# A change to a kernel

A Trainium2 kernel in raw Bass. Each change is traced through the code before it is run; then its result is given, and at the end why.

## The inputs

From the reference program:

~~~python
D_MODEL = 1024
BATCH = 1
SEQ = 256
DEPTH = 1
HEAD_DIM = 64
ROPE_DIM = HEAD_DIM // 4
ROPE_THETA = 500000.0
Q_BLOCK = 128
EPS = 1e-6
NEG_INF = -1e30
FORCED_SCORE = 1e6
NSA_HEADS = 8
NSA_KV_HEADS = 2
NSA_GROUP = NSA_HEADS // NSA_KV_HEADS
CMP_LEN = 32
CMP_STRIDE = 16
CMP_HIDDEN = 128
SLC_BLOCK = 64
SLC_TOPN = 8
WINDOW = 512
DSA_HEADS = 8
KV_LORA = 128
NOPE_DIM = HEAD_DIM - ROPE_DIM
IDX_HEADS = 8
IDX_DIM = 64
IDX_TOPK_MAX = 256
D_FF = ((8 * D_MODEL + 3 * 256 - 1) // (3 * 256)) * 256
IN_SPLITS = (NSA_HEADS * HEAD_DIM,) + (NSA_KV_HEADS * HEAD_DIM,) * 6 + (
    3 * NSA_HEADS, DSA_HEADS * HEAD_DIM, KV_LORA, ROPE_DIM, IDX_HEADS * IDX_DIM, IDX_DIM, IDX_HEADS)
IN_WIDTH = sum(IN_SPLITS)
GRID_W = 64
CTX_LEN = 256
CHUNK = 64
GLA_HEADS = 4
GLA_DK = 64
GLA_DV = 128
GLA_GATE_RANK = 16
GLA_GATE_TAU = 16.0
RET_HEADS = 4
RET_DK = 128
RET_DV = 128
RET_GAMMA_EXP0 = 5
ROPE_BASE = 10000.0
N_EXPERTS = 16
EC_CAPACITY_FACTOR = 2
EXPERT_FF = 1408
N_ADA = 6
def setup_inputs(seed=0):
    out = dict(first_inputs(seed))
    for name, value in second_inputs(seed + 1).items():
        if name != "x":
            out[name + "_2"] = value
    return out
def setup_inputs(seed=0):
    import zlib
    import numpy as np
    out = dict(_drawn_inputs(seed))
    spreads = {}
    factors = {'g_post_mix': 2.863,
     'g_post_ffn': 3.322,
     'cmp_pe': 2.953,
     'cmp_b1': 8.0,
     'cmp_b2': 8.0,
     'g_kv_norm': 3.778,
     'norm1_w_2': 5.189,
     'gla_gate_b_2': 5.672,
     'gla_norm_w_2': 8.0,
     'ret_norm_w_2': 8.0,
     'norm2_w_2': 5.898}
    for name, (base, spread) in spreads.items():
        noise = np.random.default_rng([zlib.crc32(name.encode()), seed]).standard_normal(out[name].shape)
        drawn = base * np.exp(spread * noise) if base else spread * noise
        out[name] = jnp.asarray(drawn.astype(out[name].dtype))
    for name, factor in factors.items():
        out[name] = (out[name] * factor).astype(out[name].dtype)
    return out
~~~

## The kernel

This version passes the check below. Parts that the changes do not touch are left out, as marked.

~~~python
import math
import numpy as np
import concourse.bass as bass
from concourse import mybir
from contextlib import ExitStack
F32 = mybir.dt.float32
U32 = mybir.dt.uint32
R32 = mybir.dt.float32r
ALU = mybir.AluOpType
ACT = mybir.ActivationFunctionType
AX = mybir.AxisListType
# ... lines 12 to 21 stand in the diff
Z_COLS = (1024, 1056)
# ... lines 23 to 27 left out
    for g, (_, w) in enumerate(groups):
# ... lines 29 to 32 left out
DENSE = {"in1": (G_IN1, 8), "out1": (G_OUT, 8), "gu": (G_GU, 8), "dn": (G_OUT, 22), "in2": (G_IN2, 8), "out2": (G_OUT, 8)}
PLAN = {k: dense_plan(*v) for k, v in DENSE.items()}
PLAN_CTX = dense_plan(G_CTX, 8)
def weave(done, counts, needs, main, turns):
    out = []
    while any(done[k] < counts[k] for k in main):
        for k in turns:
            if done[k] < counts[k] and all(done[a] >= n for a, n in needs.get((k, done[k]), ())):
                out.append(k)
                done[k] += 1
    return out
def schedules():
    n = {"p": 3, "f": 40, "0": 18, "1": 18, "i": 24, "d": 7, "c": 14}
    done = dict.fromkeys(n, 0)
    att = weave(done, n, {}, "p", "fp")
    needs = {}
# ... lines 49 to 54 left out
    att += "f" * (n["f"] - done["f"])
    n = {"u": 8, "n": 5}
# ... lines 57 to 67 stand in the diff
def const_table():
# ... lines 69 to 99 left out
    al, bl = a % 64, b % 64
# ... lines 101 to 110 left out
    tt = np.stack([p, p + 128], axis=1)
# ... lines 112 to 117 left out
        at, parts = 0, []
# ... lines 119 to 130 left out
PO = {}
_at = 0
for _n, _w in PCOLS:
    PO[_n] = (_at, _w)
# ... lines 135 to 149 left out
    def sig(self, name, *index):
        engine, lane, *event = name.split()
        key = f"{engine}_{lane}"
        if key not in self.sems:
            self.sems[key] = self.make(f"s_{key}")
        n = self.count[key] = self.count.get(key, 0) + 1
        if event:
            if self.dry:
                assert (name, *index) not in self.value, (name, index)
                self.value[(name, *index)] = n
            assert self.value[(name, *index)] == n, (name, index)
        self.latest[engine] = (self.sems[key], n)
        return self.sems[key], 1
    def at(self, name, *index):
        if self.dry:
            return None, 0
        engine, lane, _ = name.split()
        return self.sems[f"{engine}_{lane}"], self.value[(name, *index)]
# ... lines 168 to 172 left out
    def wait_ge(self, s, v):
        if s is not None and self.met.get(id(s), 0) < v:
            self.met[id(s)] = v
            self.e.wait_ge(s, v)
class Dry:
    def then_inc(self, s, n):
        return self
    def wait_ge(self, s, v):
        pass
# ... lines 182 to 189 left out
def build(nc, D, out, coff):
    ctx = ExitStack()
    with ctx:
# ... lines 193 to 197 left out
        sig, at, prev = book.sig, book.at, book.prev
        ncst = D["consts"].shape[1]
        CT = sb("CT", ncst)
        PT = sb("PT", NPAR)
# ... lines 202 to 207 left out
        ring = sb("ring", NRING)
        arena = sb("arena", ARENA)
        PS = ctx.enter_context(nc.psum_tensor("PS", [128, 8, 512], F32))
        PSF = PS[:, :, :].rearrange("p b n -> p (b n)")
        Xv = X[:, :].rearrange("p (t d) -> p t d", t=2)
        top = [0]
        places = {}
        def al(n):
            o = top[0]
            top[0] += n
            assert top[0] <= ARENA, (top[0], ARENA)
            v = arena[:, o:o + n]
            places[id(v)] = (v, arenaR[:, o:o + n])
            return v
        def rnd(v):
            return places[id(v)][1]
        def two(v):
            return v.rearrange("p (t d) -> p t d", t=2)
        mods2, mc2, affs2, lg = al(2048), al(64), al(48), al(8)
# ... lines 227 to 232 left out
        top[0] = at_start
        pr = al(2 * 2544)
# ... lines 235 to 237 left out
        top[0] = top_pr
        QT, DQT, IQT = al(1024), al(1024), al(1024)
# ... lines 240 to 251 left out
        top[0] = at_start
        Y1, s21, st2 = al(2048), al(8), al(4)
        Y1v = two(Y1)
        top[0] = top_pr
        HH2, gq = al(2048), al(1024)
        SG, SR = arena[:, ARENA - 2048:ARENA - 1024], arena[:, ARENA - 1024:ARENA]
        top[0] = base
        GU, th = al(22 * 256), al(512)
# ... lines 260 to 266 left out
        top[0] = base_c
        Y2, s22, GUH = al(2048), al(8), al(5632)
        Y2v = two(Y2)
        top[0] = bottom2
        hT2 = al(2048)
# ... lines 272 to 274 left out
        junk3, st3 = al(2048), al(4)
        top[0] = base2
        pj = al(2 * 3616)
        pjv = two(pj)
        pjg = al(1024)
        GW2, GBr2 = pjg[:, 0:512], pjg[:, 512:1024]
        OG, OR = pjv[:, :, 512:1024], pjv[:, :, 1568:2080]
# ... lines 282 to 295 stand in the diff
        top[0] = base2
        junkf, st4, YE, AF, s4, AT, m8, MK, RKN = al(2048), al(4), al(4096), al(32), al(8), al(256), al(8), al(32), al(32)
# ... lines 298 to 301 left out
        def C(name, lo=0, hi=None):
            late, o, w = coff[name]
            return (CT2 if late else CT)[:, o + lo:o + (w if hi is None else hi)]
        def PR(name, lo=0, hi=None):
            o, w = PO[name]
# ... lines 307 to 312 stand in the diff
        sinA = C("sinA").rearrange("p (t c) -> p t c", t=2).unsqueeze(2)
        once = {k: sem(f"s_{k}") for k in ("c1", "x", "consts", "par", "ga1m", "ga1f", "ga2m", "ga2f", "b2v", "x2", "gqm", "gqf",
                                           "ctx", "gw", "rlog", "gateb", "consts2", "gw2", "gateb2", "gnorm", "fin", "out")}
        def loaded(name):
            return once[name], 16
# ... lines 318 to 321 left out
        SRC, ORDER = {}, []
# ... lines 323 to 325 left out
        def want_ada(n):
            u = n % 24
            want("ada", n, (D["w_ada"] if n < 24 else D["w_ada_2"])[u], SLOT)
        def want_dense(S, i):
            g, k0, kk = PLAN[S][i]
            n = kk * DENSE[S][0][g][1]
            want(S, i, D["w_" + S][i][:, 0:n], n)
        n_ada = 0
        for n_ada in range(8):
# ... lines 335 to 338 left out
        n_ada = 8
# ... lines 340 to 353 left out
        for k in FFN:
# ... lines 355 to 360 left out
                want("ctx", i, D["w_ctx"][i][:, 0:n], n)
# ... lines 362 to 374 stand in the diff
        for grp in range(4):
            for x, (f0, fw) in enumerate(THIRD):
# ... lines 377 to 381 left out
        for S in PLAN:
            for i in range(len(PLAN[S])):
                HIGH[S, i] = len(HIGH)
# ... lines 385 to 395 stand in the diff
            BEFORE[k] = [holder[x] for x in range(s, s + m) if holder[x] is not None]
            for x in range(s, s + m):
                holder[x] = k
        def slot(name, i):
            s, n = PLACE[name, i]
            w = SRC[name, i][1]
            return Slot(ring[:, s * SLOT:s * SLOT + w], ringR[:, s * SLOT:s * SLOT + w], (s_ring[s], 16 * n))
        def high(S, i):
            o = (NRAW + HIGH[S, i] % NHIGH) * SLOT
# ... lines 405 to 410 stand in the diff
                return at("pe cmp mm", i)
# ... lines 412 to 416 left out
        def out_ready(S, g, t):
            last = max(i for i, x in enumerate(PLAN[S]) if x[0] == g)
# ... lines 419 to 424 stand in the diff
            cact, parts = (cact1, ada_parts) if n < 24 else (cact2, ada_parts) if n < 32 else (cact3, ada_parts3)
            return cact.rearrange("p (k m) -> p k m", k=8), parts[:, 256 * (n % 2):256 * (n % 2) + 256]
# ... lines 427 to 433 left out
        def tensor(e):
            w = Waits(e)
            mm = e.matmul
# ... lines 437 to 468 stand in the diff
                    b = banks[k // 2 % len(banks)]
                    w.wait_ge(*at(f"v {S} x0"))
                    w.wait_ge(*at(f"a {S} x1"))
                    for f in free(k):
                        w.wait_ge(*f)
                    for j in (k, k + 1):
                        for t in range(2):
                            i = tr(PS[:, b, 256 * (j % 2) + 128 * t:256 * (j % 2) + 128 * t + 128], two(junk)[:, t, 128 * j:128 * j + 128])
                    i.then_inc(*sig(f"pe {S} tr", k))
                    yield
            def dense(S, xh, xl, bank, free):
                groups, nk = DENSE[S]
                for n, (g, k0, kk) in enumerate(PLAN[S]):
                    wc = groups[g][1]
# ... lines 483 to 730 left out
                def free(g, t):
                    return [at("v nf h", 6), at("a nf h", 4)] if g < 2 else [at("v gu gn", g - 2, t)]
                d = dense("gu", tile(rnd(HH3)), tile(rnd(hT)), lambda g, t: 2 * (g % 2) + t, free)
# ... lines 734 to 740 left out
            def context():
# ... lines 742 to 776 left out
                L, KW = two(CX[:, 0:1024]), CX[:, 1024:2048].rearrange("p (d t n) -> p d t n", d=2, t=2)
# ... lines 778 to 821 left out
            lanes = {"g": ffn(), "c": context()}
            for k in FFN:
# ... lines 824 to 871 stand in the diff
# ... lines 872 to 884 left out
                for d in range(2):
                    for t in range(2):
                        w.wait_ge(*at("v gla ke", 7))
                        w.wait_ge(*at("a gla qs", 7))
                        if d:
                            w.wait_ge(*at("v gla pm", 0, t))
                        for h in range(4):
# ... lines 892 to 899 stand in the diff
                        for d in range(2):
                            w.wait_ge(*at("v gla pm", 1, 1))
                            i = mm(PS[:, 4 + t, 128 * h:128 * h + 128], PM[d][:, 512 * t + 128 * h:512 * t + 128 * h + 128],
                                   pjv[:, t, 512 + 128 * h:640 + 128 * h], start=first, stop=False, skip_group_check=True)
                            first = False
# ... lines 905 to 922 left out
                for k in range(4):
# ... lines 924 to 929 left out
                    if k % 2:
                        i.then_inc(*sig("pe gla ot", k // 2))
# ... lines 932 to 937 stand in the diff
                    for k in range(4):
# ... lines 939 to 946 stand in the diff
                            i.then_inc(*sig("pe ret tr", n, k // 2))
                yield
                for h in range(4):
# ... lines 950 to 958 left out
                    w.wait_ge(*at("v ret pr", h))
# ... lines 960 to 965 stand in the diff
                            mm(PS[:, b, 0:128], p[:, 256 * j + 128 * t:256 * j + 128 * t + 128], pjv[:, j, 2592 + 128 * h:2720 + 128 * h], start=j == 0, stop=j == 1)
                        mm(PS[:, b, 128:384], RQT[:, 256 * h + 128 * t:256 * h + 128 * t + 128], SR[:, 256 * h:256 * h + 256], start=True, stop=True).then_inc(*sig("pe ret o", h, t))
                    yield
                yield
                for k in range(4):
# ... lines 971 to 976 left out
# ... lines 977 to 988 stand in the diff
                pass
# ... lines 990 to 1082 left out
        def vector(e):
            w = Waits(e)
            tt, ts, cp = e.tensor_tensor, e.tensor_scalar, e.tensor_copy
            def stt(o, a, s, b, o0, o1):
                return e.scalar_tensor_tensor(out=o, in0=a, scalar=s, in1=b, op0=o0, op1=o1)
            def chain():
                w.wait_ge(*prev("v"))
            def silu(name, cols, cact, th):
                ov = cact.rearrange("p (k m) -> p k m", k=8)
                m = 32 // len(cols)
                for n, c in enumerate(cols):
                    t8 = th[:, 8 * n:8 * n + 8]
                    w.wait_ge(*at(f"a {name} th", n))
                    stt(t8, t8, 1.0, PR(c), ALU.add, ALU.mult).then_inc(*sig(f"v {name} th", n))
                    chain()
# ... lines 1098 to 1121 stand in the diff
                stt(dst[:, 0:8], mv[:, base_ + 8:base_ + 16, which], 1.0, g, ALU.add, ALU.mult)
                cp(dst[:, 8:16], mv[:, base_:base_ + 8, which]).then_inc(*sig(f"v {S} affine"))
            def norm(S, src, junk, st, banks, aff, dst):
# ... lines 1125 to 1138 left out
            def halves(S, j, hi, lo):
                chain()
                cp(hi, lo[0]).then_inc(*sig(f"v {S} xh", j))
                chain()
                tt(lo[1], lo[0], hi, ALU.subtract).then_inc(*sig(f"v {S} xl", j))
            def pieces(x, o):
                return x[:, o:o + 512], rnd(x)[:, o:o + 512]
            def low(S, n):
                if n < len(PLAN[S]):
                    s = slot(S, n)
                    w.wait_ge(*s.ready)
                    w.wait_ge(*at(f"a {S} hi", n))
                    tt(s.viewr, s.view, high(S, n), ALU.subtract).then_inc(*sig(f"v {S} lo", n))
            def group_end(S, n):
                g, k0, kk = PLAN[S][n]
                return g if k0 + kk == DENSE[S][1] else None
# ... lines 1155 to 1487 left out
            def log_sigmoid(S, dst, x, u):
                chain()
                stt(u, x, -1.0, x, ALU.mult, ALU.max).then_inc(*sig(f"v {S} abs"))
                w.wait_ge(*at(f"a {S} ln"))
                return stt(dst, x, 0.0, u, ALU.min, ALU.subtract)
# ... lines 1493 to 1575 left out
            for t in range(2):
                post("dn", t, Y2v, s22, mods[:, 1024:2048])
# ... lines 1578 to 1584 stand in the diff
            chain()
            for j in range(4):
                cp(rnd(HH4)[:, 512 * j:512 * j + 512], hT2[:, 512 * j:512 * j + 512]).then_inc(*sig("v in2 xh", j))
            w.wait_ge(*at("pe in2 z"))
            chain()
            for j in range(4):
# ... lines 1591 to 1603 stand in the diff
                w.wait_ge(*at("g ret gate", n))
                for t in range(2):
                    for h in range(4):
                        o = O[:, t, 128 * h:128 * h + 128]
# ... lines 1608 to 1633 stand in the diff
                    for t in range(2):
                        w.wait_ge(*at("a gla kn", n))
                        tt(KN[:, d, t, :], EK[n % 2][:, 0:256], pjv[:, t, 256:512], ALU.mult).then_inc(*sig("v gla kn", n))
# ... lines 1637 to 1690 left out
                cp(hT2[:, 0:512], PS[:, 0, :]).then_inc(*sig("v gla ot"))
                yield
            def retention():
# ... lines 1694 to 1704 stand in the diff
                        tt(tv[:, 0], x1, cb, ALU.mult)
# ... lines 1706 to 1739 left out
                for t in range(2):
# ... lines 1741 to 1744 left out
                    ts(sv[:, 0, t, :], sv[:, 0, t, :], 1.0 / 128, None, ALU.mult).then_inc(*sig("v ret"))
                    chain()
                    tt(o4, o4, sv[:, 0, t, :].unsqueeze(2).broadcast_to([128, 4, 128]), ALU.subtract).then_inc(*sig("v ret mean", t))
# ... lines 1748 to 1765 stand in the diff
                w.wait_ge(*out_ready("out2", 1, t))
# ... lines 1767 to 1841 left out
        def scalar(e):
# ... lines 1843 to 1846 left out
            def chain():
                w.wait_ge(*prev("a"))
# ... lines 1849 to 1860 stand in the diff
            def norm(S, src, junk, st, banks, aff, dst, free=()):
# ... lines 1862 to 1868 left out
                for k in range(0, 8, 2):
                    if k % 4 == 0:
# ... lines 1871 to 1874 left out
                        else:
                            for j in (k, k + 1):
                                i = act(dst[:, 256 * j:256 * j + 256], PS[:, b, 256 * (j % 2):256 * (j % 2) + 256], ACT.Identity,
                                        scale=aff[:, j:j + 1], bias=aff[:, 8 + j:9 + j])
                            i.then_inc(*sig(f"a {S} h", k))
                    yield
            def top_half(S, n):
                if n < len(PLAN[S]):
                    s = slot(S, n)
                    w.wait_ge(*s.ready)
                    if high_before[S, n] is not None:
                        w.wait_ge(*used(*high_before[S, n]))
                    act(high(S, n), s.view, ACT.Copy).then_inc(*sig(f"a {S} hi", n))
            def group_end(S, n):
                g, k0, kk = PLAN[S][n]
                return g if k0 + kk == DENSE[S][1] else None
# ... lines 1891 to 2061 left out
            def log_sigmoid(S, u):
                w.wait_ge(*at(f"v {S} abs"))
                act(u, u, ACT.Exp, scale=-1.0).then_inc(*sig(f"a {S} exp"))
                chain()
                act(u, u, ACT.Ln, bias=1.0).then_inc(*sig(f"a {S} ln"))
            def context():
# ... lines 2068 to 2093 left out
                KW = CX[:, 1024:2048].rearrange("p (d t n) -> p d t n", d=2, t=2)
# ... lines 2095 to 2112 left out
            lanes = {"g": ffn(), "c": context()}
# ... lines 2114 to 2127 left out
            w.wait_ge(*at("v ctx pre", 1))
# ... lines 2129 to 2149 stand in the diff
                    w.wait_ge(*ready[t])
                    for h in range(4):
                        chain()
# ... lines 2153 to 2165 stand in the diff
                for d in range(2):
# ... lines 2167 to 2187 left out
                yield
# ... lines 2189 to 2199 stand in the diff
                for h in range(4):
                    act(DM[:, 512 * h:512 * h + 512], C("Rm"), ACT.Exp, scale=lg[:, 4 + h:5 + h])
                    act(TH[:, 512 * h:512 * h + 512], C("Rp"), ACT.Exp, scale=lg[:, h:h + 1]).then_inc(*sig("a ret dm", h))
                yield
                yield
# ... lines 2205 to 2212 stand in the diff
                        w.wait_ge(*at("v ret ga"))
                        act(GAr, GAr, ACT.Exp).then_inc(*sig("a ret ga"))
                    yield
                    yield
                    yield
# ... lines 2218 to 2231 stand in the diff
            for t in range(2):
# ... lines 2233 to 2260 left out
        def gpsimd(e):
            w = Waits(e)
            def chain():
                w.wait_ge(*prev("g"))
# ... lines 2265 to 2289 left out
            for h in range(4):
                dm, t_ = DM[:, 512 * h:512 * h + 512], TH[:, 512 * h:512 * h + 512]
                w.wait_ge(*at("a ret dm", h))
                e.tensor_tensor(dm, dm, t_, ALU.mult).then_inc(*sig("g ret"))
# ... lines 2294 to 2299 stand in the diff
                    th_, gg = TH[:, 512 * (2 * n + t):512 * (2 * n + t) + 512], pjv[:, t, c0:c0 + 512]
                    w.wait_ge(*at("a ret th", n, t))
                    e.tensor_scalar(th_, th_, 0.5, 0.5, ALU.mult, ALU.add).then_inc(*sig("g ret"))
                    chain()
                    e.tensor_tensor(gg, gg, th_, ALU.mult).then_inc(*sig("g ret"))
# ... lines 2305 to 2314 stand in the diff
            w.wait_ge(*at("a nr sq", 1))
# ... lines 2316 to 2319 left out
        def sync(e):
            w = Waits(e)
            for k in ORDER:
                s, _ = PLACE[k]
# ... lines 2324 to 2354 left out
        c0, n = groups[g]
# ... lines 2356 to 2361 left out
    I = {k: np.asarray(v) for k, v in I.items()}
# ... lines 2363 to 2374 left out
    gate, up = I["w_gate_up"][0][:, 0:2816], I["w_gate_up"][0][:, 2816:]
    gu = [x[:, f:f + 256] for f in range(0, 2816, 256) for x in (gate, up)]
# ... lines 2377 to 2436 left out
~~~

## The check

Each version is built for the chip and then run in the instruction-level simulator with its race detector on. The run must end, and the outputs must be finite and agree with the reference within bounds. A version can fail by a data race, a semaphore race, a deadlock, NaN or inf, wrong values, a read of memory that it has not written, or a refusal by the build. The simulator fills memory that was never written with NaN and refuses most reads of bytes that still belong to an earlier tile.

## Change 1, to the kernel above

~~~diff
--- before.py
+++ after.py
@@ -12,10 +12,11 @@
 SLOT = 2048
 NRAW = 9
 NHIGH = 3
+KEPT = 4
 EPS = 1e-6
 NEG = -1e30
 G_IN1 = [(0, 512), (512, 512), (1024, 512), (1536, 512), (2048, 496)]
-G_IN2 = [(0, 512), (512, 512), (1056, 512), (1568, 512), (2080, 512), (2592, 512), (3104, 512)]
+G_IN2 = [(0, 512), (1568, 512), (2080, 512), (512, 512), (2592, 512), (3104, 512), (1056, 512)]
 G_CTX = [(256, 256), (512, 512), (2080, 512), (2592, 512)]
 G_GU = [(512 * g, 512) for g in range(11)]
 G_OUT = [(0, 512), (512, 512)]
@@ -57,11 +58,10 @@
     nf = list("un") + ["u"] * 7 + ["n"] * 4
     n = {"g": 23, "c": 22}
     ffn = weave(dict.fromkeys(n, 0), n, {}, "gc", "gc")
-    n2 = list("un") + ["u"] * 9 + ["n"] * 4
-    n = {"f": 22, "g": 17, "r": 17}
-    done = dict.fromkeys(n, 0)
-    gla = weave(done, n, {}, "gr", "fgr")
-    gla += "f" * (n["f"] - done["f"])
+    n2 = list("uuunuuuunnnn") + ["u"] * 10
+    n = {"w": 14, "g": 16, "r": 17, "t": 2}
+    needs = {("g", 1): [("w", 3)], ("g", 10): [("w", 9)], ("r", 0): [("w", 6)], ("r", 5): [("w", 11)], ("t", 0): [("w", 12)], ("t", 1): [("w", 14)]}
+    gla = weave(dict.fromkeys(n, 0), n, needs, "wgrt", "wgrt")
     return att, nf, ffn, n2, gla
 ATT, NF, FFN, N2, GLA = schedules()
 LATE = ("Mf", "Mb", "mskf", "mskb", "Rp", "Rm", "cosR", "sinR", "H4")
@@ -282,14 +282,16 @@
         after_pj = top[0]
         HH4 = al(2048)
         top[0] = after_pj
-        RQT, RKT = al(1024), al(1024)
+        top[0] = after_pj + 2048
         SGN = [al(32), al(32)]
         KEf = al(2048)
         Lf, QEf, QS, GAr = al(1024), al(1024), al(64), al(16)
         GZx = al(256)
         assert top[0] <= ARENA - 2048
-        scr = ring[:, NRAW * SLOT:(NRAW + NHIGH) * SLOT]
-        TH, DM, tmpG, gn = scr[:, 0:2048], scr[:, 2048:4096], scr[:, 4096:5120], scr[:, 5120:6144]
+        scr = ring[:, KEPT * SLOT:NRAW * SLOT]
+        TH, DM, RQT, RKT = scr[:, 0:2048], scr[:, 2048:4096], scr[:, 4096:5120], scr[:, 5120:6144]
+        gqT, gkT, PM1, tmpG = scr[:, 6144:6656], scr[:, 6656:7168], scr[:, 7168:8192], scr[:, 8192:9216]
+        EK = [scr[:, 9216:9728], scr[:, 9728:10240]]
         top[0] = after_pj + 2048
         Y3, HH5, HH6 = al(2048), al(1024), al(1024)
         Y3v = two(Y3)
@@ -307,6 +309,7 @@
             return PT[:, o + lo:o + (w if hi is None else hi)]
         ada_parts3, cact3, th3 = PR("wuk"), PR("wuv", 0, 256), PR("wuv", 256, 272)
         GWc, GBrc = PR("wuk"), PR("wuv")
+        gn = PT[:, PO["wuk"][0]:PO["wuk"][0] + 1024]
         GZW = PR("wz").rearrange("p (k n) -> p k n", k=8)
         ident = C("ident")
         cosA = C("cosA").rearrange("p (t c) -> p t c", t=2).unsqueeze(2)
@@ -362,13 +365,13 @@
             seen[k] += 1
         for i in range(len(PLAN["dn"])):
             want_dense("dn", i)
-        for j in range(5):
+        for j in range(16):
             want_ada(n_ada + j)
-        n_ada += 5
-        for i in range(len(PLAN["in2"])):
+            if j in (2, 4):
+                want_dense("in2", j // 2 - 1)
+        first_in2 = len(ORDER)
+        for i in range(2, len(PLAN["in2"])):
             want_dense("in2", i)
-        for j in range(11):
-            want_ada(n_ada + j)
         for i in range(len(PLAN["out2"])):
             want_dense("out2", i)
         first_moe = len(ORDER)
@@ -385,11 +388,18 @@
         high_before = {}
         for (S, i), j in HIGH.items():
             high_before[S, i] = next((k for k, v in HIGH.items() if v == j - NHIGH), None)
+        turn = {k: n + (20 if k in (("in2", 0), ("in2", 1)) else 0) for n, k in enumerate(ORDER)}
         PLACE, BEFORE, uses, holder = {}, {}, [0] * (NRAW + NHIGH), [None] * (NRAW + NHIGH)
         for k, j in HIGH.items():
             holder[NRAW + j % NHIGH] = k
         for n, k in enumerate(ORDER):
-            s = n % NRAW if n < first_moe else 2 * ((n - first_moe + (first_moe % NRAW + 1) // 2) % ((NRAW + NHIGH) // 2))
+            if n == first_moe:
+                for x in range(KEPT, NRAW):
+                    holder[x] = ("mixer", None)
+            if n < first_moe:
+                s = min(range(NRAW if n < first_in2 else KEPT), key=lambda x: -1 if holder[x] is None else turn[holder[x]])
+            else:
+                s = (4, 6, 2, 0, 8, 10)[(n - first_moe) % 6]
             m = 1 if n < first_moe else 2
             uses[s] += 1
             PLACE[k] = (s, uses[s])
@@ -405,6 +415,8 @@
             g, k0, kk = PLAN[S][i]
             return ringR[:, o:o + kk * DENSE[S][0][g][1]]
         def used(name, i):
+            if name == "mixer":
+                return at("pe ret ot", 1)
             if name == "ada":
                 return at("pe ada mm", i)
             if name == "w1c":
@@ -419,6 +431,8 @@
             return at(f"pe {S} slot", last) if t else at(f"pe {S} t0", g)
         def tile(x):
             return lambda k, t: x[:, 256 * k + 128 * t:256 * k + 128 * t + 128]
+        def ada_bank(n):
+            return 6 if n > 31 and n % 2 == 0 else 7
         def ada_names(n):
             return ("ada1", "ba1", mc, mods) if n < 24 else ("ada2" if n < 32 else "ada3", "ba2", mc2, mods2)
         def ada_bufs(n):
@@ -437,32 +451,43 @@
             def tr(o, i):
                 k = i.shape[0]
                 return e.transpose(o, i, ident[0:k, 0:k])
-            def ada(n):
+            def ada_mm(n):
                 name = ada_names(n)[0]
-                cact, part = ada_bufs(n)
-                s = slot("ada", n)
+                cact, _ = ada_bufs(n)
+                s, b = slot("ada", n), ada_bank(n)
                 wv = s.view.rearrange("p (k n) -> p k n", k=8)
                 w.wait_ge(*s.ready)
                 w.wait_ge(*at(f"v {name} cact"))
                 if n:
-                    w.wait_ge(*at("v ada out", n - 1))
+                    w.wait_ge(*at("v ada out", n - 1 if n < 33 else n - 2))
                 for k in range(8):
                     j = k % 4
-                    i = mm(PS[32 * j:32 * j + 32, 7, 0:256], cact[:, k, :], wv[:, k, :], start=k < 4, stop=k >= 4, tile_position=(0, 32 * j))
+                    i = mm(PS[32 * j:32 * j + 32, b, 0:256], cact[:, k, :], wv[:, k, :], start=k < 4, stop=k >= 4, tile_position=(0, 32 * j))
                 i.then_inc(*sig("pe ada mm", n))
-                yield
+            def ada_out(n):
+                _, part = ada_bufs(n)
+                b = ada_bank(n)
                 w.wait_ge(*loaded("consts"))
                 w.wait_ge(*at("a ada acc", n))
                 if ada_row(n) is not None:
-                    i = mm(PS[:, 7, 256:512], C("selb"), part, start=True, stop=True)
+                    i = mm(PS[:, b, 256:512], C("selb"), part, start=True, stop=True)
                 else:
                     for c in range(2):
-                        i = mm(PS[:, 7, 256 + 2 * c:258 + 2 * c], part[:, 128 * c:128 * c + 128], C("selc"), start=True, stop=True)
+                        i = mm(PS[:, b, 256 + 2 * c:258 + 2 * c], part[:, 128 * c:128 * c + 128], C("selc"), start=True, stop=True)
                 i.then_inc(*sig("pe ada out", n))
-                yield
             def adas(first, last):
                 for n in range(first, last):
-                    yield from ada(n)
+                    ada_mm(n)
+                    yield
+                    ada_out(n)
+                    yield
+            def adas_ahead(first, last):
+                for n in range(first, last + 1):
+                    if n < last:
+                        ada_mm(n)
+                    if n > first:
+                        ada_out(n - 1)
+                    yield
             def norm(S, junk, banks, free):
                 yield
                 for k in range(0, 8, 2):
@@ -824,48 +849,49 @@
                 next(lanes[k])
             for _ in dense("dn", tile(rnd(GUH)), tile(rnd(GU)), lambda g, t: 2 * t + g, lambda g, t: [at("v gu gn", 10, 0), at("v gu gn", 10, 1)]):
                 pass
-            lanes = {"u": adas(32, 37), "n": norm("n2", junk3, (4, 5, 6), lambda k: [at("a gu gt", 10), at("a ctx sr", 3), at("v ctx sr", 2)] if k < 6 else [at("a n2 h", 0)])}
+            lanes = {"u": adas_ahead(32, 48), "n": norm("n2", junk3, (4, 5), lambda k: [at("a gu gt", 10), at("a ctx sr", 3), at("v ctx sr", 2)] if k < 4 else [at("a n2 h", 0) if k == 4 else at("v n2 h", 2)])}
             for k in N2:
                 next(lanes[k])
             w.wait_ge(*at("v n2 h", 6))
             w.wait_ge(*at("a n2 h", 4))
+            w.wait_ge(*at("v ada out", 46))
             for k in range(8):
                 i = mm(PS[0:32, 6, 0:256], GZW[:, k, :], hT2[:, 256 * k:256 * k + 256], start=k == 0, stop=k == 7)
             i.then_inc(*sig("pe in2 z"))
-            for _ in dense("in2", tile(rnd(HH4)), tile(rnd(hT2)), lambda g, t: 2 * (g % 2) + t,
-                           lambda g, t: [at("v dn y", 0), at("v dn y", 1)] if g < 2 else [at("v in2 ev" if t else "a in2 ev", g - 2)]):
-                pass
+            def w_in2():
+                def free(g, t):
+                    if g:
+                        return [at("v in2 ev" if t else "a in2 ev", g - 1)]
+                    return [at("v ada out", 47) if t else at("v dn y", 1)]
+                yield from dense("in2", tile(rnd(HH4)), tile(rnd(hT2)), lambda g, t: 7 if t else 2, free)
             def gla():
-                gqT, gkT = hT2[:, 0:512], hT2[:, 512:1024]
+                w.wait_ge(*loaded("gw2"))
+                w.wait_ge(*at("v in2 z"))
+                w.wait_ge(*at("v dn y", 1))
+                for t in range(2):
+                    mm(PS[:, t, :], GZx[0:32, 128 * t:128 * t + 128], GW2[0:32, :], start=True, stop=True).then_inc(*sig("pe gla pre", t))
+                yield
                 w.wait_ge(*loaded("consts2"))
                 w.wait_ge(*at("a in2 ev", 0))
                 w.wait_ge(*at("v in2 ev", 0))
-                w.wait_ge(*at("a in2 ev", 6))
-                w.wait_ge(*at("v in2 ev", 6))
+                w.wait_ge(*at("v gla pre", 1))
                 for n, c0 in enumerate((0, 256)):
                     for k in range(2):
                         for t in range(2):
                             i = tr(PS[:, n, 256 * k + 128 * t:256 * k + 128 * t + 128], pjv[:, t, c0 + 128 * k:c0 + 128 * k + 128])
                     i.then_inc(*sig("pe gla qk", n))
                 yield
-                yield
-                w.wait_ge(*loaded("gw2"))
-                w.wait_ge(*at("v in2 z"))
-                for t in range(2):
-                    w.wait_ge(*at("v gla gq"))
-                    w.wait_ge(*at("a gla gk"))
-                    mm(PS[:, t, :], GZx[0:32, 128 * t:128 * t + 128], GW2[0:32, :], start=True, stop=True).then_inc(*sig("pe gla pre", t))
-                yield
                 L = two(Lf)
                 KN = pjv[:, :, 0:512].rearrange("p t (d n) -> p d t n", d=2)
                 KE = KEf.rearrange("p (d h t) -> p d h t", d=2, h=4)
                 QE = QEf.rearrange("p (d c t) -> p d c t", d=2, c=2)
-                PM = [Lf, hT2[:, 0:1024]]
+                PM = [Lf, PM1]
                 n = 0
                 for d in range(2):
                     M = C("Mf") if d == 0 else C("Mb")
                     for t in range(2):
                         w.wait_ge(*at("v gla L"))
+                        w.wait_ge(*(at("a gla gk") if n else at("v gla gq")))
                         if n > 1:
                             w.wait_ge(*at("a gla kn", n - 2))
                         mm(PS[:, n % 2, 0:256], M, L[:, t, 256 * d:256 * d + 256], start=True, stop=True).then_inc(*sig("pe gla kn", n))
@@ -892,8 +918,8 @@
                             i = mm(PS[:, t, 128 * h:128 * h + 128], KE[:, d, h, 128 * t:128 * t + 128], QE[:, d, h // 2, 128 * t:128 * t + 128], start=True, stop=True)
                         i.then_inc(*sig("pe gla sc", d, t))
                     yield
-                w.wait_ge(*at("v n2 h", 6))
-                w.wait_ge(*at("a n2 h", 4))
+                w.wait_ge(*at("a in2 ev", 3))
+                w.wait_ge(*at("v in2 ev", 3))
                 for t in range(2):
                     first = True
                     for h in range(4):
@@ -932,6 +958,8 @@
                 yield
             def retention():
                 yield
+                w.wait_ge(*at("v dn y", 1))
+                w.wait_ge(*at("v in2 z"))
                 yield
                 for n, c0 in enumerate((1568, 2080)):
                     w.wait_ge(*at("v ret ro", 1, 1))
@@ -939,8 +967,6 @@
                         b = 3 if k < 2 else 6
                         if n and k % 2 == 0:
                             w.wait_ge(*(at("v ret tr", 0) if k == 0 else at("a ret tr", 0)))
-                        elif k % 2 == 0:
-                            w.wait_ge(*(at("v in2 z") if k else at("v in2 ev", 5)))
                         for t in range(2):
                             i = tr(PS[:, b, 256 * (k % 2) + 128 * t:256 * (k % 2) + 128 * t + 128], pjv[:, t, c0 + 128 * k:c0 + 128 * k + 128])
                         if k % 2:
@@ -960,6 +986,8 @@
                     p = pjv[:, h % 2, 2080:2592]
                     for t in range(2):
                         b = 6 if t else 3
+                        w.wait_ge(*at("a in2 ev", 4))
+                        w.wait_ge(*at("v in2 ev", 4))
                         if h and t:
                             w.wait_ge(*at("v ret o", h - 1, 1))
                         for j in range(2):
@@ -977,12 +1005,14 @@
                     if k % 2:
                         i.then_inc(*sig("pe ret ot", k // 2))
                 yield
-            lanes = {"f": adas(37, 48), "g": gla(), "r": retention()}
+            def gate_tanh():
+                yield
+                yield
+            lanes = {"w": w_in2(), "g": gla(), "r": retention(), "t": gate_tanh()}
             for k in GLA:
                 next(lanes[k])
             hh2 = [tile(rnd(HH5)), tile(rnd(HH6))]
-            ll2 = [tile(rnd(hT2)), tile(rnd(RKT))]
-            for _ in dense("out2", lambda k, t: hh2[k // 4](k % 4, t), lambda k, t: ll2[k // 4](k % 4, t), lambda g, t: 2 * t + g,
+            for _ in dense("out2", lambda k, t: hh2[k // 4](k % 4, t), tile(rnd(hT2)), lambda g, t: 2 * t + g,
                            lambda g, t: [at("v gla ot"), at("a gla ot"), at("v ret ot"), at("a ret ot")]):
                 pass
             for _ in norm("nr", junkf, (4, 5, 6, 7), lambda k: [at("v ada out", 47)]):
@@ -1098,24 +1128,32 @@
                     i = ts(ov[:, :, n * m:n * m + m], t8.unsqueeze(2).broadcast_to([128, 8, m]), 0.5, None, ALU.mult)
                     i.then_inc(*sig(*((f"v {name} cact",) if n == len(cols) - 1 else (f"v {name} part", n))))
             def ada(n):
+                yield
+                ada_out(n)
+                yield
+            def ada_out(n):
                 _, bias, mcol, mrow = ada_names(n)
-                yield
+                b = ada_bank(n)
                 w.wait_ge(*at("pe ada out", n))
                 r = ada_row(n)
                 if r is not None:
                     w.wait_ge(*loaded(("ga1m", "ga1f") [r.start // 1024] if n < 24 else ("ga2m", "ga2f")[r.start // 1024]))
-                    i = tt(mrow[:, r], PS[:, 7, 256:512], mrow[:, r], ALU.add)
+                    i = tt(mrow[:, r], PS[:, b, 256:512], mrow[:, r], ALU.add)
                 else:
                     w.wait_ge(*loaded("c1" if n < 24 else "par"))
                     for z in range(2):
                         c = 2 * (n % 24) + z
                         m = 2 * (c if c < 16 else c - 8)
-                        i = ts(mcol[:, m:m + 2], PS[:, 7, 256 + 2 * z:258 + 2 * z], PR(bias, c, c + 1), None, ALU.add)
+                        i = ts(mcol[:, m:m + 2], PS[:, b, 256 + 2 * z:258 + 2 * z], PR(bias, c, c + 1), None, ALU.add)
                 i.then_inc(*sig("v ada out", n))
-                yield
             def adas(first, last):
                 for n in range(first, last):
                     yield from ada(n)
+            def adas_ahead(first, last):
+                for n in range(first, last + 1):
+                    if n > first:
+                        ada_out(n - 1)
+                    yield
             def affine(S, mcol, base_, which, g, dst):
                 mv = mcol.rearrange("p (n c) -> p n c", c=2)
                 chain()
@@ -1578,7 +1616,7 @@
             silu("ada3", ("c2", "cx"), cact3, th3)
             low("in2", 0)
             low("in2", 1)
-            lanes = {"u": adas(32, 37), "n": norm("n2", Xv, junk3, st3, (4, 5, 6), affs2[:, 0:16], hT2)}
+            lanes = {"u": adas_ahead(32, 48), "n": norm("n2", Xv, junk3, st3, (4, 5), affs2[:, 0:16], hT2)}
             for k in N2:
                 next(lanes[k])
             w.wait_ge(*at("a n2 h", 4))
@@ -1591,13 +1629,18 @@
                 c = slice(512 * j, 512 * j + 512)
                 tt(rnd(hT2)[:, c], hT2[:, c], rnd(HH4)[:, c], ALU.subtract).then_inc(*sig("v in2 xl", j))
             cp(GZx[0:32, :], PS[0:32, 6, 0:256]).then_inc(*sig("v in2 z"))
-            for n in range(len(PLAN["in2"])):
-                low("in2", n + 2)
-                g = group_end("in2", n)
-                if g is not None:
-                    c0, wc = G_IN2[g]
-                    w.wait_ge(*out_ready("in2", g, 1))
-                    cp(pjv[:, 1, c0:c0 + wc], PS[:, 2 * (g % 2) + 1, 0:wc]).then_inc(*sig("v in2 ev", g))
+            def w_in2():
+                for n in range(len(PLAN["in2"])):
+                    low("in2", n + 2)
+                    g = group_end("in2", n)
+                    if g is not None:
+                        c0, wc = G_IN2[g]
+                        w.wait_ge(*out_ready("in2", g, 1))
+                        cp(pjv[:, 1, c0:c0 + wc], PS[:, 7, 0:wc]).then_inc(*sig("v in2 ev", g))
+                    if n == 13:
+                        low("out2", 0)
+                        low("out2", 1)
+                    yield
             def head_norm(S, n, O, c0):
                 sv = SGN[n].rearrange("p (a t h) -> p a t h", a=4, t=2)
                 w.wait_ge(*at(f"g {S} rs"))
@@ -1608,26 +1651,23 @@
                         i = stt(o, o, sv[:, 2, t, h:h + 1], pjv[:, t, c0 + 128 * h:c0 + 128 * h + 128], ALU.mult, ALU.mult)
                 i.then_inc(*sig(f"v {S} hn"))
             def gla():
-                gqT, gkT = hT2[:, 0:512], hT2[:, 512:1024]
-                EK = [hT2[:, 1024:1536], hT2[:, 1536:2048]]
+                L = two(Lf)
+                w.wait_ge(*loaded("gateb2"))
+                for t in range(2):
+                    w.wait_ge(*at("pe gla pre", t))
+                    tt(L[:, t, :], PS[:, t, :], GBr2, ALU.add).then_inc(*sig("v gla pre", t))
+                log_sigmoid("glag", Lf, Lf, QEf).then_inc(*sig("v gla"))
+                chain()
+                ts(Lf, Lf, 1.0 / 16.0, None, ALU.mult).then_inc(*sig("v gla L"))
+                yield
                 w.wait_ge(*loaded("consts2"))
                 w.wait_ge(*at("pe gla qk", 0))
                 cp(gqT, PS[:, 0, :]).then_inc(*sig("v gla gq"))
                 yield
-                yield
-                L = two(Lf)
-                w.wait_ge(*loaded("gateb2"))
-                for t in range(2):
-                    w.wait_ge(*at("pe gla pre", t))
-                    tt(L[:, t, :], PS[:, t, :], GBr2, ALU.add).then_inc(*sig("v gla pre", t))
-                log_sigmoid("glag", Lf, Lf, QEf).then_inc(*sig("v gla"))
-                chain()
-                ts(Lf, Lf, 1.0 / 16.0, None, ALU.mult).then_inc(*sig("v gla L"))
-                yield
                 KE = KEf.rearrange("p (d h t) -> p d h t", d=2, h=4)
                 QE = QEf.rearrange("p (d c t) -> p d c t", d=2, c=2)
                 KN = pjv[:, :, 0:512].rearrange("p t (d n) -> p d t n", d=2)
-                PM = [Lf, hT2[:, 0:1024]]
+                PM = [Lf, PM1]
                 QSv = QS.rearrange("p (d c n) -> p d c n", d=2, c=2)[:, :, :, 0:8]
                 n = 0
                 for d in range(2):
@@ -1694,11 +1734,11 @@
                 cosR = C("cosR").rearrange("p (t c) -> p t c", t=2)
                 sinR = C("sinR").rearrange("p (t c) -> p t c", t=2)
                 w.wait_ge(*loaded("consts2"))
-                w.wait_ge(*at("a in2 ev", 6))
-                for t in range(2):
-                    for n, (c0, tmp) in enumerate(((1568, RKT), (2080, tmpG))):
+                w.wait_ge(*at("a in2 ev", 2))
+                for t in range(2):
+                    for n, c0 in enumerate((1568, 2080)):
                         x = pjv[:, t, c0:c0 + 512].rearrange("p (h d) -> p h d", h=4)
-                        tv = tmp.rearrange("p (f h c) -> p f h c", f=4, h=4)
+                        tv = tmpG.rearrange("p (f h c) -> p f h c", f=4, h=4)
                         cb, sbn = (v[:, t].unsqueeze(1).broadcast_to([128, 4, 64]) for v in (cosR, sinR))
                         x1, x2 = x[:, :, 0:64], x[:, :, 64:128]
                         chain()
@@ -1748,18 +1788,18 @@
                 yield
                 head_norm("ret", 1, OR, 3104)
                 w.wait_ge(*at("pe ret ot", 0))
-                cp(RKT[:, 0:512], PS[:, 3, :]).then_inc(*sig("v ret ot"))
-                yield
-            lanes = {"f": adas(37, 48), "g": gla(), "r": retention()}
+                cp(hT2[:, 1024:1536], PS[:, 3, :]).then_inc(*sig("v ret ot"))
+                yield
+            def gate_tanh():
+                yield
+                yield
+            lanes = {"w": w_in2(), "g": gla(), "r": retention(), "t": gate_tanh()}
             for k in GLA:
                 next(lanes[k])
             affine("nr", mc2, 16, 0, PR("n2"), affs2[:, 16:32])
-            low("out2", 0)
-            low("out2", 1)
             for j in range(4):
                 w.wait_ge(*at("a gla ot" if j < 2 else "a ret ot"))
-                x = pieces(hT2, 512 * j) if j < 2 else pieces(RKT, 512 * j - 1024)
-                halves("out2", j, rnd(HH5 if j < 2 else HH6)[:, 512 * (j % 2):512 * (j % 2) + 512], x)
+                halves("out2", j, rnd(HH5 if j < 2 else HH6)[:, 512 * (j % 2):512 * (j % 2) + 512], pieces(hT2, 512 * j))
             for n in range(4):
                 low("out2", n + 2)
             for t in range(2):
@@ -1849,12 +1889,19 @@
             def silu(name, cols, th):
                 for n, c in enumerate(cols):
                     act(th[:, 8 * n:8 * n + 8], PR(c), ACT.Tanh, scale=0.5).then_inc(*sig(f"a {name} th", n))
-            def ada(n):
+            def ada_acc(n):
                 _, part = ada_bufs(n)
                 w.wait_ge(*at("pe ada mm", n))
-                act(part, PS[:, 7, 0:256], ACT.Copy).then_inc(*sig("a ada acc", n))
-                yield
-                yield
+                act(part, PS[:, ada_bank(n), 0:256], ACT.Copy).then_inc(*sig("a ada acc", n))
+            def ada(n):
+                ada_acc(n)
+                yield
+                yield
+            def adas_ahead(first, last):
+                for n in range(first, last + 1):
+                    if n < last:
+                        ada_acc(n)
+                    yield
             def adas(first, last):
                 for n in range(first, last):
                     yield from ada(n)
@@ -2129,21 +2176,26 @@
             silu("ada3", ("c2", "cx"), th3)
             top_half("in2", 0)
             top_half("in2", 1)
-            lanes = {"u": adas(32, 37), "n": norm("n2", Xv, junk3, st3, (4, 5, 6), affs2[:, 0:16], hT2, [at("v dn x", 0), at("v dn x", 1)])}
+            lanes = {"u": adas_ahead(32, 48), "n": norm("n2", Xv, junk3, st3, (4, 5), affs2[:, 0:16], hT2, [at("v dn x", 0), at("v dn x", 1)])}
             for k in N2:
                 next(lanes[k])
             w.wait_ge(*at("pe n2 tr", 6))
             load("gw2", GW2[0:32, :], D["gate_w"])
             load("gateb2", GBr2, row("gateb"))
-            for n in range(len(PLAN["in2"])):
-                top_half("in2", n + 2)
-                g = group_end("in2", n)
-                if g is not None:
-                    c0, wc = G_IN2[g]
-                    w.wait_ge(*out_ready("in2", g, 0))
-                    act(pjv[:, 0, c0:c0 + wc], PS[:, 2 * (g % 2), 0:wc], ACT.Copy).then_inc(*sig("a in2 ev", g))
-            w.wait_ge(*at("pe in2 slot", len(PLAN["in2"]) - 1))
+            w.wait_ge(*at("pe ada out", 47))
             load("gnorm", gn, row("gnorm"))
+            def w_in2():
+                for n in range(len(PLAN["in2"])):
+                    top_half("in2", n + 2)
+                    g = group_end("in2", n)
+                    if g is not None:
+                        c0, wc = G_IN2[g]
+                        w.wait_ge(*out_ready("in2", g, 0))
+                        act(pjv[:, 0, c0:c0 + wc], PS[:, 2, 0:wc], ACT.Copy).then_inc(*sig("a in2 ev", g))
+                    if n == 13:
+                        top_half("out2", 0)
+                        top_half("out2", 1)
+                    yield
             def squares(S, n, O, T1, ready):
                 sv = SGN[n].rearrange("p (a t h) -> p a t h", a=4, t=2)
                 for t in range(2):
@@ -2153,13 +2205,10 @@
                         i = act(T1[:, 0:128], O[:, t, 128 * h:128 * h + 128], ACT.Square, accum_out=sv[:, 1, t, h:h + 1])
                         i.then_inc(*sig(*((f"a {S} sq",) if t and h == 3 else (f"a {S}",))))
             def gla():
-                gkT = hT2[:, 512:1024]
-                EK = [hT2[:, 1024:1536], hT2[:, 1536:2048]]
+                log_sigmoid("glag", QEf)
+                yield
                 w.wait_ge(*at("pe gla qk", 1))
                 act(gkT, PS[:, 1, :], ACT.Copy).then_inc(*sig("a gla gk"))
-                yield
-                yield
-                log_sigmoid("glag", QEf)
                 yield
                 QSv = QS.rearrange("p (d c n) -> p d c n", d=2, c=2)[:, :, :, 0:8]
                 n = 0
@@ -2189,11 +2238,13 @@
                 w.wait_ge(*at("pe gla ot", 1))
                 act(hT2[:, 512:1024], PS[:, 1, :], ACT.Copy).then_inc(*sig("a gla ot"))
                 yield
-            def gate_tanh(n, c0):
-                for t in range(2):
-                    w.wait_ge(*at("g ret dm", 2 * n + t))
-                    w.wait_ge(*at("v in2 ev", 6))
-                    act(TH[:, 512 * (2 * n + t):512 * (2 * n + t) + 512], pjv[:, t, c0:c0 + 512], ACT.Tanh, scale=0.5).then_inc(*sig("a ret th", n, t))
+            def gate_tanh():
+                for n, c0, g in ((1, 3104, 5), (0, 1056, 6)):
+                    for t in range(2):
+                        w.wait_ge(*at("g ret dm", 2 * n + t))
+                        w.wait_ge(*at("v in2 ev", g))
+                        act(TH[:, 512 * (2 * n + t):512 * (2 * n + t) + 512], pjv[:, t, c0:c0 + 512], ACT.Tanh, scale=0.5).then_inc(*sig("a ret th", n, t))
+                    yield
             def retention():
                 w.wait_ge(*loaded("consts2"))
                 w.wait_ge(*at("v ctx lg"))
@@ -2205,8 +2256,6 @@
                 for n in range(2):
                     w.wait_ge(*at("pe ret tr", n, 1))
                     act((RQT, RKT)[n][:, 512:1024], PS[:, 6, :], ACT.Copy).then_inc(*sig("a ret tr", n))
-                gate_tanh(1, 3104)
-                gate_tanh(0, 1056)
                 yield
                 for h in range(4):
                     if h == 0:
@@ -2218,14 +2267,12 @@
                 squares("ret", 1, OR, RQT[:, 0:128], [at("v ret mean", 0), at("v ret mean", 1)])
                 yield
                 w.wait_ge(*at("pe ret ot", 1))
-                act(RKT[:, 512:1024], PS[:, 6, :], ACT.Copy).then_inc(*sig("a ret ot"))
-                yield
-            lanes = {"f": adas(37, 48), "g": gla(), "r": retention()}
+                act(hT2[:, 1536:2048], PS[:, 6, :], ACT.Copy).then_inc(*sig("a ret ot"))
+                yield
+            lanes = {"w": w_in2(), "g": gla(), "r": retention(), "t": gate_tanh()}
             for k in GLA:
                 next(lanes[k])
-            w.wait_ge(*at("v ret pr", 3))
-            w.wait_ge(*at("g ret gate", 0))
-            for n in range(6):
+            for n in range(2, 4):
                 top_half("out2", n)
             for _ in norm("nr", Xv, junkf, st4, (4, 5, 6, 7), affs2[:, 16:32], hT2, [at("v out2 x", 0), at("v out2 x", 1)]):
                 pass
@@ -2294,6 +2341,10 @@
                 chain()
                 e.tensor_tensor(dm[:, 0:128], dm[:, 0:128], ident, ALU.add)
                 e.tensor_tensor(dm[:, 384:512], dm[:, 384:512], ident, ALU.add).then_inc(*sig("g ret dm", h))
+            w.wait_ge(*at("pe gla qe", 7))
+            w.wait_ge(*at("v gla ke", 7))
+            e.memset(Lf, 0.0)
+            e.memset(PM1, 0.0).then_inc(*sig("g gla pm"))
             w.wait_ge(*loaded("gnorm"))
             for n, c0 in ((1, 3104), (0, 1056)):
                 for t in range(2):
@@ -2305,10 +2356,6 @@
                     chain()
                     i = e.tensor_tensor(gg, gg, gn[:, 512 * n:512 * n + 512], ALU.mult)
                     i.then_inc(*sig(*(("g ret gate", n) if t else ("g ret",))))
-            w.wait_ge(*at("pe gla qe", 7))
-            w.wait_ge(*at("v gla ke", 7))
-            e.memset(Lf, 0.0)
-            e.memset(hT2[:, 0:1024], 0.0).then_inc(*sig("g gla pm"))
             for S, n in (("gla", 0), ("ret", 1)):
                 w.wait_ge(*at(f"a {S} sq"))
                 rstd(S, dst=SGN[n][:, 16:24], ms=SGN[n][:, 8:16], d=128)
~~~

### Trace

1. Hunks in order.
- Constants: `KEPT = 4`; `G_IN2` reordered to 0, 1568, 2080, 512, 2592, 3104, 1056.
- `schedules`: N2 gets 17 `u` and 5 `n`; GLA becomes the lanes w, g, r, t with `needs`.
- Arena: RQT and RKT leave HH4's place. `scr` moves from the high slots to ring slots 4 to 8; gqT, gkT, PM1 and EK join it. `gn` moves to PT at `wuk`.
- Load order: all 16 ada loads come before in2 pieces 2 to 13, with pieces 0 and 1 among them.
- Placement: least `turn` first; a `mixer` holder guards slots 4 to 8.
- PE: ada alternates banks 6 and 7, norm n2 uses 4 and 5, in2 uses 2 and 7, and the gla and ret waits are rewritten.
- Vector: `adas_ahead`, `w_in2`, gla reordered, one tmpG, ret output to hT2.
- Scalar: the same lanes, `gnorm` after `pe ada out` 47, `gate_tanh` as lane t.
- GpSimd: the two memsets move ahead of the gate work.

2. Lane counts. `adas_ahead(32, 48)` yields 17 times; N2 has 3 + 4 + 10 = 17 `u`. The norm yields 1 + 4, and N2 has 5 `n`. Scalar retention: dm, an empty step, tr, then three yields for each of four h, squares, ot: 3 + 12 + 2 = 17. These agree.

3. Ada banks. Is bank 6 free for ada 32? Its old user was norm n2, behind ctx waits. Now `ada_mm(32)` waits for `v ada3 cact`, which follows `a ada3 th`; both are issued after the ctx work on vector and scalar, which are in-order queues. ada 33 (bank 7) waits for `v ada out` 31, and ada 34 (bank 6) for 32. The part buffer of ada 34 is rewritten only after `pe ada mm` 34, which PE issues after `ada_out(32)`. No conflict appears.

4. N2 norm. k = 0, 2, 4, 6 use banks 4, 5, 4, 5. k = 4 waits for `a n2 h` 0 and k = 6 for `v n2 h` 2, the two readers. `pe in2 z` in bank 6 waits for `v ada out` 46, the last bank-6 reader. In2 t1 in bank 7 waits for `v ada out` 47. Bank 2 held dn's t = 1, which `v dn y` 1 frees.

5. Size of scr: slots 4 to 8 are 5 × 2048 = 10240 columns, and EK ends at 10240. Can in2 piece 0 or 1 still sit there when scr is written? gqT follows `pe gla qk`, which waits for `a in2 ev` 0 and `v in2 ev` 0. Scalar's TH and DM come at r0, after six w steps and so after `out_ready` of group 2. Both orders put pieces 0 and 1 behind. All ada reads precede `pe ada out` 47.

6. Ring progress. If pieces 0 and 1 occupied two of slots 0 to 3, piece p would replace piece p − 2. `low("in2", p)` at step p − 2 then needs PE's use of piece p − 2, whose bank waits are evacuations from earlier steps. There is no cycle. After the mixer, slots 4 to 8 wait for `pe ret ot` 1.

7. GLA order. Round i appends w, then g, r, t where allowed. w runs in rounds 1 to 14. g1 falls in round 3, so g15 falls in round 17. r0 falls in round 6, r5 in 11, r16 in 22. hT2 is overwritten by gla ot and ret ot only after all 14 pieces. t0 falls in round 12 and t1 in round 14.

8. PE gla and ret banks. `pe gla qk` into banks 0 and 1 waits for `v gla pre` 1. kn 0 waits for `v gla gq` and kn 1 for `a gla gk`. ret's banks 3 and 6 wait for `v dn y` 1 and `v in2 z`. ret's value columns wait for `a in2 ev` 4 and `v in2 ev` 4. Each reader is matched.

9. gn. The scalar load waits for `pe ada out` 47, so cact3 and the parts are no longer read. The width assumes `wuk` and `wuv` are adjacent; PCOLS is left out. GpSimd's early memset needs only `pe gla qe` 7 and `v gla ke` 7, which do not need the gate.

10. `gate_tanh` on scalar. t0 is n = 1, c0 = 3104, g = 5. It waits for `g ret dm` 2 and 3 and `v in2 ev` 5, then reads `pjv[:, t, 3104:3616]`. For t = 1 vector wrote those columns, and the wait covers them. For t = 0 scalar itself wrote them: `act(pjv[:, 0, c0:c0 + wc], PS[:, 2, 0:wc], ACT.Copy).then_inc(*sig("a in2 ev", g))`, at w step n = 11. Who waits for that increment before the Tanh?

11. In round 12 scalar runs w11 (`top_half` 13, then the copy), g10, r6, t0. r6 is the first yield of h = 1 and issues nothing. g10 is in the left-out lines; counting back from ot at g15, it lies before the gla squares, probably among steps where scalar would have nothing to do. No printed line between copy and Tanh waits for a scalar increment. `v in2 ev` 5 waits for PE's t1 output, not for scalar's copy. PE consumes `a in2 ev` 5 only in `free(6, 0)`, and that order comes back through group 6, after t0's wait. `g ret dm` is far older.

12. Round 14 repeats it: w13 writes `pjv[:, 0, 1056:1568]`, then `top_half` of out2 0 and 1 waits for slots and for PE's use of in2 pieces, and t1 reads those columns. Nothing there waits for `a in2 ev` 6.

13. Does queue order on one engine suffice? The Trainium skill states for VectorE that a read after a write with no semaphore can be stale, and gives a ScalarE accumulator case too. This kernel treats scalar that way: `log_sigmoid` puts `chain()` between Exp and Ln, and `squares` puts one before each Square into T1. In the old order `log_sigmoid("glag", QEf)` with its `chain()` was gla's third step and came ahead of `gate_tanh` in retention's third. It now runs at g0, long before groups 5 and 6 are written, so that cover is gone.

14. Remaining reads: vector's rope keeps `chain()` before the first multiply, and the shared tmpG is rewritten behind it. out2 reads hT2 after `a gla ot` or `a ret ot` with `halves` chaining.

15. Weighing. Banks, ring and lanes close. The open place is scalar's Tanh of columns that scalar's own Copy wrote, ordered by nothing printed; a chain in the unseen g10 or g12 could still close it. The forecast is a data race on `pjv[:, 0, 3104:3616]`, then on `pjv[:, 0, 1056:1568]`.

Verdict before the run: it fails with a data race (chance of passing: 37 in 100).

### Result

The version failed with a data race.

~~~text
RaceCondition: Single-core race (core 0)
READ(arena) without proper synchronization with prior op WRITE(arena) which is Activation instruction #351, but this READ is only synchronized with Activation instructions through #350.
Prior Instruction I-1373 : ACT Activation wait:S[s_pe_in2]>=18 out=[dt.float32@arena_set+9116:[[23161, 128], [1, 512]]] in=[dt.float32@PS_set+1024:[[4096, 128], [1, 512]], 0, 1, 0] func=ActivationFunctionType.Copy  update:S[s_a_in2]++1
Current Instruction I-1376 : ACT Activation wait:S[s_v_in2]>=29 out=[dt.float32@ring_set+9216:[[24576, 128], [1, 512]]] in=[dt.float32@arena_set+9116:[[23161, 128], [1, 512]], 0, 0.5, 0] func=ActivationFunctionType.Tanh  update:S[s_a_ret]++1
~~~

## Trying a fix

Steps 10 to 13 found it. Activation #351, I-1373, is the Copy of in2 group 5 for t = 0; I-1376 is the first Tanh reading arena 9116, and its S[s_v_in2]>=29 does not cover that Copy. Both Tanh groups need `a in2 ev`, g, once before the t loop.

~~~diff
--- before.py
+++ after.py
@@ -2241,4 +2241,5 @@
             def gate_tanh():
                 for n, c0, g in ((1, 3104, 5), (0, 1056, 6)):
+                    w.wait_ge(*at("a in2 ev", g))
                     for t in range(2):
                         w.wait_ge(*at("g ret dm", 2 * n + t))
~~~

Scalar now waits for its own Copy of group 5, then of group 6, before each pair of Tanh reads. Both Copies are issued earlier, at w steps 11 and 13, so the waits cannot deadlock, and no signal count changes. The remaining risk is a later fault that the stopped run hid, in the left-out gla lines or the ring reuse after the mixer. The traced orders there close, so passing is likely. Chance of passing: 80 in 100.

The patched version passed the check.

The run confirms that waiting for `a in2 ev`, g, before each pair of Tanh reads closes the reported race, and that no later fault stood behind it in the check; the patched version was not run on a chip. The patch cures the fault and keeps all of the change. The t = 0 reads still wait for vector's t = 1 copy, as in the failing version. The wait for group 6 mends the second place, but no run tested it alone.

## Why change 1 failed

The rule that decides the case is the message's: issue order on one engine, PE's matmuls aside, does not order a read after a write. The Trainium skill reports such stale reads, measured on trn2 for VectorE pairs and for a ScalarE accumulator output used as the next operation's `scale`. The Copy and Tanh here were not run on a chip, so whether they would read stale data there is open.

Before the change PE waited for `a in2 ev` 6 ahead of `pe gla qk`, and scalar waited for `pe gla qk` 1 in gla's first step.

The trace in hindsight. The trace's forecast was right, and by the true cause. Steps 10 and 11 decided it: `v in2 ev` 5 "waits for PE's t1 output, not for scalar's copy".

Step 6's "piece p would replace piece p − 2" is too broad: by the printed `turn` rule pieces 2 and 3 would replace ada loads, and a later piece would replace piece 0; that there is no cycle still holds. Step 13 is incomplete: it credits only the `chain()` in `log_sigmoid`, while the earlier cover was also PE's wait for `a in2 ev` 6, passed on through `pe gla qk` 1.

Steps 11, 12 and 15 rested on left-out scalar code, and step 9 on the left-out PCOLS. The first result settles g10: nothing there ordered the pair. The second place, `pjv[:, 0, 1056:1568]`, is a likely race that no run showed, since the failing run stopped at its first error; the patched version orders it too.

To carry over. When a change interleaves a producer loop with its consumers, check each read of a buffer half against the engine that wrote that half, the reader's own engine included, and list the transitive waits that the old order supplied.
